# A change to a kernel

A Trainium2 kernel in Tile. Each change is traced through the code before it is run; then its result is given, and at the end why.

## The inputs

From the reference program:

~~~python
D_MODEL = 1024
BATCH = 1
SEQ = 512
DEPTH = 1
N_HEADS = 16
N_KV_HEADS = 2
GROUP = N_HEADS // N_KV_HEADS
HEAD_DIM = 64
WINDOW = 128
BLOCK = 128
ATTN_SCALE = 1.0 / math.sqrt(HEAD_DIM)
NEG_INF = -1e30
POOL_WINDOWS = (2, 4, 8, 16)
N_POOL_GROUPS = len(POOL_WINDOWS)
POOL_GROUP = 128
POOL_W = N_POOL_GROUPS * POOL_GROUP
Q_W = N_HEADS * HEAD_DIM
KV_W = N_KV_HEADS * HEAD_DIM
IN_W = Q_W + 2 * KV_W + POOL_W + 2 * D_MODEL
SPLITS = (Q_W, Q_W + KV_W, Q_W + 2 * KV_W, Q_W + 2 * KV_W + POOL_W, Q_W + 2 * KV_W + POOL_W + D_MODEL)
PEER_HEADS = 8
N_KEYS = 128
N_EXPERTS = N_KEYS * N_KEYS
D_KEY = 256
D_HALF = D_KEY // 2
PEER_TOPK = 16
PEER_CHUNK = 128
EPS = 1e-5
MIX_WIDTH = D_MODEL
ATTN_WIDTH = MIX_WIDTH // 2
ATTN_HEADS = ATTN_WIDTH // HEAD_DIM
SGU_WIDTH = MIX_WIDTH - ATTN_WIDTH
SGU_GROUP_DIM = 64
SGU_GROUPS = SGU_WIDTH // SGU_GROUP_DIM
SGU_CHUNK = 128
DILATED_PATTERNS = ((128, 1), (512, 4), (2048, 16))
BLOCK_Q = 128
ROPE_THETA = 500000.0
def setup_inputs(seed=0):
    out = dict(first_inputs(seed))
    for name, value in second_inputs(seed + 1).items():
        if name != "x":
            out[name + "_2"] = value
    return out
def setup_inputs(seed=0):
    import zlib
    import numpy as np
    out = dict(_drawn_inputs(seed))
    spreads = {}
    factors = {'attn_sinks': 5.386, 'sgu_ln_gain_2': 6.123, 'sgu_ln_bias_2': 33.727}
    for name, (base, spread) in spreads.items():
        noise = np.random.default_rng([zlib.crc32(name.encode()), seed]).standard_normal(out[name].shape)
        drawn = base * np.exp(spread * noise) if base else spread * noise
        out[name] = __import__('jax').numpy.asarray(drawn.astype(out[name].dtype))
    for name, factor in factors.items():
        out[name] = (out[name] * factor).astype(out[name].dtype)
    return out
~~~

## The kernel

This version passes the check below.

~~~python
from contextlib import ExitStack
import numpy as np
import concourse.bass as bass
import concourse.tile as tile
from concourse import mybir
from concourse._compat import with_exitstack
F32 = mybir.dt.float32
F32R = mybir.dt.float32r
BF16 = mybir.dt.bfloat16
I32 = mybir.dt.int32
U32 = mybir.dt.uint32
AF = mybir.ActivationFunctionType
OP = mybir.AluOpType
AX = mybir.AxisListType
PSUM = bass.MemoryType.PSUM
S = 512
D = 1024
NT = S // 128
ND = D // 128
NEG = -1e30
NPARK = 64
INV_FREQ = [1.0, 0.1939227432012558, 0.03760603070259094, 0.007292664609849453,
            0.0014142135623842478, 0.00027424818836152554, 5.3182957344688475e-05, 1.0313385246263351e-05]
TWO_PI = [6.28125, 0.0019378662109375, -2.562999725341797e-06, 3.968374517882012e-09]
PI_LO = 3.1415925
def row_bcast(ap, n):
    return bass.AP(tensor=ap.tensor, offset=ap.offset, ap=[[0, 128], [1, n]])
@with_exitstack
def body(ctx: ExitStack, tc: tile.TileContext, A: dict, out: bass.AP):
    nc = tc.nc
    V, SC, PE, GP, SY = nc.vector, nc.scalar, nc.tensor, nc.gpsimd, nc.sync
    const = ctx.enter_context(tc.tile_pool(name="const", bufs=1, reuse_waits="tile"))
    resid = ctx.enter_context(tc.tile_pool(name="resid", bufs=1, reuse_waits="tile"))
    sm = ctx.enter_context(tc.tile_pool(name="sm", bufs=8, reuse_waits="tile"))
    def cload(name, shape, dt=F32):
        t = const.tile(shape, dt, name="c_" + name)
        SY.dma_start(t, A[name])
        return t
    ident = cload("ident", [128, 128])
    b_in = cload("b_in", [128, 30])
    pool_scale = cload("pool_scale", [128, 4])
    eps = const.tile([128, 2], F32, name="eps")
    V.memset(eps[:, 0:1], 1e-5)
    V.memset(eps[:, 1:2], 1e-6)
    gn = ctx.enter_context(tc.tile_pool(name="gn", bufs=2, reuse_waits="tile"))
    def gain(name):
        g = gn.tile([128, D], F32, name="gain", tag="gain")
        SY.dma_start(g, row_bcast(A[name], D))
        return g
    hres = resid.tile([128, NT, D], F32, name="hres")
    def f(ap):
        return ap.bitcast(F32)
    def rstd_of(ss, n, which):
        sd = sm.tile([128, 1], F32, name="sd")
        SC.activation(sd, ss, AF.Sqrt, bias=eps[:, which:which + 1], scale=1.0 / n)
        r = sm.tile([128, 1], F32, name="rs")
        V.reciprocal(r, sd)
        return r
    def sumsq(junk_pool, x, n):
        junk = junk_pool.tile([128, n], BF16, name="junk", tag="junk", bufs=1)
        ss = sm.tile([128, 1], F32, name="ss")
        SC.activation(junk, x, AF.Square, accum_out=ss)
        return ss
    def split_psum(ps, hi, lo, scale=None):
        if scale is None:
            SC.activation(hi, ps, AF.Copy)
            V.tensor_tensor(lo, ps, f(hi), op=OP.subtract)
        else:
            SC.activation(hi, ps, AF.Copy, scale=scale)
            V.scalar_tensor_tensor(lo, ps, scale, f(hi), op0=OP.mult, op1=OP.subtract)
    wps = []
    def wload(src, shape):
        pool = wps[-1]
        raw = pool.tile(shape, F32, name="wraw", tag="wraw", bufs=3)
        SY.dma_start(raw, src)
        hi = pool.tile(shape, F32R, name="whi", tag="whi")
        SC.activation(hi, raw, AF.Copy)
        lo = pool.tile(shape, F32R, name="wlo", tag="wlo")
        V.tensor_tensor(lo, raw, f(hi), op=OP.subtract)
        return hi, lo
    def mm3(ps, ah, al, bh, bl, start, stop):
        PE.matmul(ps, lhsT=ah, rhs=bh, start=start, stop=False)
        PE.matmul(ps, lhsT=ah, rhs=bl, start=False, stop=False)
        PE.matmul(ps, lhsT=al, rhs=bh, start=False, stop=stop)
    def to_feature(pst, xs_of, hi, lo, nd=ND):
        for t in range(NT):
            xs = xs_of(t)
            sl = slice(t * 128, (t + 1) * 128)
            for c in range(nd // 4):
                ps = pst.tile([128, 4, 128], F32, name="tr", tag="tr")
                for k in range(4):
                    d = 4 * c + k
                    PE.transpose(ps[:, k, :], xs[:, d * 128:(d + 1) * 128], ident)
                split_psum(ps, hi[:, 4 * c:4 * c + 4, sl], lo[:, 4 * c:4 * c + 4, sl])
    def fm_block(ps, wh, wl, xh, xl, nk):
        for k in range(nk):
            mm3(ps, wh[:, k, :], wl[:, k, :], xh[:, k, :], xl[:, k, :], k == 0, k == nk - 1)
    def token_major(pmm, wname, ncol, nk, xh, xl, sink, group=2):
        cols = range(ncol) if isinstance(ncol, int) else ncol
        for c in cols:
            pss = [pmm.tile([128, 512], F32, name="mm", tag="mm") for _ in range(NT)]
            kp0 = 0
            while kp0 < nk // 2:
                kps = range(kp0, min(kp0 + (group if kp0 + group >= nk // 2 else 1), nk // 2))
                ws = {kp: wload(A[wname][c, kp], [128, 2, 512]) for kp in kps}
                for t in range(NT):
                    sl = slice(t * 128, (t + 1) * 128)
                    for kp in kps:
                        wh, wl = ws[kp]
                        for kk in range(2):
                            k = 2 * kp + kk
                            mm3(pss[t], xh[:, k, sl], xl[:, k, sl], wh[:, kk, :], wl[:, kk, :],
                                k == 0, k == nk - 1)
                    if kps[-1] == nk // 2 - 1:
                        sink(c, t, pss[t])
                kp0 = kps[-1] + 1
    with ExitStack() as st:
        wps.append(st.enter_context(tc.tile_pool(name="wpa", bufs=3, reuse_waits="tile")))
        ft = st.enter_context(tc.tile_pool(name="ft", bufs=2, reuse_waits="tile"))
        zq = st.enter_context(tc.tile_pool(name="zq", bufs=1, reuse_waits="tile"))
        pmm = st.enter_context(tc.tile_pool(name="pmm", bufs=4, space=PSUM, reuse_waits="tile"))
        pst = st.enter_context(tc.tile_pool(name="pst", bufs=2, space=PSUM, reuse_waits="tile"))
        psc = st.enter_context(tc.tile_pool(name="psc", bufs=1, space=PSUM, reuse_waits="tile"))
        xh = ft.tile([128, ND, S], F32R, name="xh", tag="fh")
        xl = ft.tile([128, ND, S], F32R, name="xl", tag="fl")
        poh = zq.tile([128, 4, S], F32R, name="poh")
        pol = zq.tile([128, 4, S], F32R, name="pol")
        with ExitStack() as s1:
            wk = s1.enter_context(tc.tile_pool(name="wkn", bufs=2, reuse_waits="tile"))
            g_mix = gain("g_mix")
            def xs_of(t):
                xt = hres[:, t, :]
                SY.dma_start(xt, A["x"][t * 128:(t + 1) * 128, :])
                r = rstd_of(sumsq(wk, xt, D), D, 0)
                xs = wk.tile([128, D], F32, name="xs")
                V.scalar_tensor_tensor(xs, xt, r, g_mix, op0=OP.mult, op1=OP.mult)
                return xs
            to_feature(pst, xs_of, xh, xl)
        def zblock(blk):
            wh, wl = wload(A["w_in"][blk], [128, ND, 128])
            ps = pmm.tile([128, S], F32, name="mm", tag="mm")
            fm_block(ps, wh, wl, xh, xl, ND)
            return ps
        with ExitStack() as s1:
            zp = s1.enter_context(tc.tile_pool(name="zp", bufs=1, reuse_waits="tile"))
            att = s1.enter_context(tc.tile_pool(name="att", bufs=2, reuse_waits="tile"))
            wk = s1.enter_context(tc.tile_pool(name="wkp", bufs=2, reuse_waits="tile"))
            mask = zp.tile([128, 256], F32, name="mask")
            SY.dma_start(mask, A["mask_swa"])
            sink = zp.tile([128, 16], F32, name="sink")
            SY.dma_start(sink, row_bcast(A["attn_sinks"], 16))
            recip = zp.tile([128, 4, 16], F32, name="recip")
            SY.dma_start(recip, A["pool_recip"])
            qT = zp.tile([128, 8, S], F32, name="qT")
            kT = zp.tile([128, S], F32, name="kT")
            vT = zp.tile([128, S], F32, name="vT")
            vtok = zp.tile([128, NT, 128], F32, name="vtok")
            for blk in [8, 9] + list(range(8)):
                ps = zblock(blk)
                b = b_in[:, blk:blk + 1]
                if blk < 8:
                    V.tensor_scalar(qT[:, blk, :], ps, b, 0.125, op0=OP.add, op1=OP.mult)
                else:
                    SC.activation(kT if blk == 8 else vT, ps, AF.Identity, bias=b)
            tps = pst.tile([128, 4, 128], F32, name="tr", tag="tr")
            for i in range(NT):
                PE.transpose(tps[:, i, :], vT[:, i * 128:(i + 1) * 128], ident)
            V.tensor_copy(vtok, tps)
            oh = ft.tile([128, ND, S], F32R, name="oh", tag="fh")
            ol = ft.tile([128, ND, S], F32R, name="ol", tag="fl")
            for i in range(NT):
                nk = 1 if i == 0 else 2
                k0 = (i + 1 - nk) * 128
                o = att.tile([128, D], F32, name="otok", bufs=1)
                for g in range(2):
                    sl = slice(64 * g, 64 * g + 64)
                    mx = sm.tile([128, 8], F32, name="mx")
                    sb = att.tile([128, 8, 256], F32, name="sb")
                    for h in range(8):
                        sp = psc.tile([128, 256], F32, name="sc", tag="sc")
                        PE.matmul(sp[:, :nk * 128], lhsT=qT[sl, h, i * 128:(i + 1) * 128],
                                  rhs=kT[sl, k0:k0 + nk * 128])
                        V.tensor_tensor_reduce(out=sb[:, h, :nk * 128], in0=sp[:, :nk * 128],
                                               in1=mask[:, 256 - nk * 128:], scale=1.0, scalar=-3.0e38,
                                               op0=OP.add, op1=OP.max, accum_out=mx[:, h:h + 1])
                    sk = sink[:, 8 * g:8 * g + 8]
                    m = sm.tile([128, 8], F32, name="m")
                    V.tensor_tensor(m, mx, sk, op=OP.max)
                    es = sm.tile([128, 8], F32, name="es")
                    V.tensor_tensor(es, sk, m, op=OP.subtract)
                    SC.activation(es, es, AF.Exp)
                    nm = sm.tile([128, 8], F32, name="nm")
                    V.tensor_scalar(nm, m, -1.0, None, op0=OP.mult)
                    sums = sm.tile([128, 8], F32, name="sums")
                    for h in range(8):
                        SC.activation(sb[:, h, :nk * 128], sb[:, h, :nk * 128], AF.Exp,
                                      bias=nm[:, h:h + 1], accum_out=sums[:, h:h + 1])
                    V.tensor_tensor(sums, sums, es, op=OP.add)
                    V.reciprocal(sums, sums)
                    po = psc.tile([128, 8, 64], F32, name="pv", tag="pv")
                    for hp in range(4):
                        tp = pst.tile([128, 4, 128], F32, name="tr", tag="tr")
                        pt = att.tile([128, 4, 128], F32, name="pt")
                        n = 0
                        for h in (2 * hp, 2 * hp + 1):
                            for k in range(nk):
                                PE.transpose(tp[:, n, :], sb[:, h, k * 128:(k + 1) * 128], ident)
                                n += 1
                        V.tensor_copy(pt[:, :n, :], tp[:, :n, :])
                        n = 0
                        for h in (2 * hp, 2 * hp + 1):
                            for k in range(nk):
                                PE.matmul(po[:, h, :], lhsT=pt[:, n, :], rhs=vtok[:, i + 1 - nk + k, sl],
                                          start=(k == 0), stop=(k == nk - 1))
                                n += 1
                    V.tensor_tensor(o[:, g * 512:(g + 1) * 512].rearrange("p (h d) -> p h d", h=8), po,
                                    sums[:, :, None].to_broadcast([128, 8, 64]), op=OP.mult)
                for c in range(2):
                    tp = pst.tile([128, 4, 128], F32, name="tr", tag="tr")
                    for k in range(4):
                        PE.transpose(tp[:, k, :], o[:, (4 * c + k) * 128:(4 * c + k + 1) * 128], ident)
                    split_psum(tp, oh[:, 4 * c:4 * c + 4, i * 128:(i + 1) * 128],
                               ol[:, 4 * c:4 * c + 4, i * 128:(i + 1) * 128])
            wgh, wgl = wload(A["w_pool_grp"], [128, 4, 128])
            for j in range(4):
                ps = zblock(10 + j)
                p = wk.tile([128, 16 + S], F32, name="pz")
                V.memset(p[:, :16], 0.0)
                SC.activation(p[:, 16:], ps, AF.Identity, bias=b_in[:, 10 + j:11 + j])
                prev, step = p, 1
                for lv in range(j + 1):
                    nx = wk.tile([128, 16 + S], F32, name="pw")
                    lo_ = 2 * step - 1
                    V.tensor_tensor(nx[:, lo_:], prev[:, lo_:], prev[:, lo_ - step:16 + S - step], op=OP.add)
                    prev, step = nx, 2 * step
                ad = wk.tile([128, S], F32, name="pad", bufs=1)
                V.scalar_tensor_tensor(ad[:, 16:], prev[:, 32:], 1.0 / step, p[:, 32:], op0=OP.mult, op1=OP.subtract)
                V.tensor_tensor(ad[:, :16], prev[:, 16:32], recip[:, j, :], op=OP.mult)
                V.tensor_tensor(ad[:, :16], ad[:, :16], p[:, 16:32], op=OP.subtract)
                ah = wk.tile([128, S], F32R, name="pah", bufs=1)
                al = wk.tile([128, S], F32R, name="pal", bufs=1)
                split_psum(ad, ah, al)
                ps = pmm.tile([128, S], F32, name="mm", tag="mm")
                mm3(ps, wgh[:, j, :], wgl[:, j, :], ah, al, True, True)
                split_psum(ps, poh[:, j, :], pol[:, j, :], pool_scale[:, j:j + 1])
        with ExitStack() as s1:
            mp = s1.enter_context(tc.tile_pool(name="mp", bufs=1, reuse_waits="tile"))
            wk = s1.enter_context(tc.tile_pool(name="wkm", bufs=2, reuse_waits="tile"))
            mh = mp.tile([128, ND, S], F32R, name="mh")
            ml = mp.tile([128, ND, S], F32R, name="ml")
            for c in range(8):
                sg = []
                for w in range(2):
                    ps = zblock(14 + 8 * w + c)
                    s_ = wk.tile([128, S], F32, name=f"sg{w}")
                    SC.activation(s_, ps, AF.Sigmoid, bias=b_in[:, 14 + 8 * w + c:15 + 8 * w + c])
                    sg.append(s_)
                wh, wl = wload(A["w_attn_up"][c], [128, ND, 128])
                ps = pmm.tile([128, S], F32, name="mm", tag="mm")
                fm_block(ps, wh, wl, oh, ol, ND)
                V.tensor_tensor(sg[0], sg[0], ps, op=OP.mult)
                wh, wl = wload(A["w_pool_up"][c], [128, 4, 128])
                ps = pmm.tile([128, S], F32, name="mm", tag="mm")
                fm_block(ps, wh, wl, poh, pol, 4)
                V.tensor_tensor(sg[1], sg[1], ps, op=OP.mult)
                V.tensor_tensor(sg[0], sg[0], sg[1], op=OP.add)
                split_psum(sg[0], mh[:, c, :], ml[:, c, :])
            def to_h(c, t, ps):
                sl = slice(c * 512, (c + 1) * 512)
                V.tensor_tensor(hres[:, t, sl], hres[:, t, sl], ps, op=OP.add)
            token_major(pmm, "w_o", 2, ND, mh, ml, to_h)
    with ExitStack() as st:
        wp = st.enter_context(tc.tile_pool(name="wpb", bufs=4, reuse_waits="tile"))
        wps.append(wp)
        keep = st.enter_context(tc.tile_pool(name="keep", bufs=1, reuse_waits="tile"))
        dram = st.enter_context(tc.tile_pool(name="dram", bufs=1, space=bass.MemoryType.DRAM))
        hp = st.enter_context(tc.tile_pool(name="hp", bufs=3, reuse_waits="tile"))
        gt = st.enter_context(tc.tile_pool(name="gt", bufs=4, reuse_waits="tile"))
        psh = st.enter_context(tc.tile_pool(name="psh", bufs=2, space=PSUM, reuse_waits="tile"))
        TD = S - 128
        TG = 16
        NG = TD // TG
        wdr = dram.tile([NG, 128, 128, TG], F32, name="wdr")
        park = dram.tile([max(NPARK, 1), 128, TD], F32, name="park")
        gff = gain("g_ffn")
        io = keep.tile([128, 128], F32, name="io")
        SY.dma_start(io, row_bcast(A["iota"], 128))
        xtok = keep.tile([128, D], F32, name="xtok")
        ix = keep.tile([128, 128], I32, name="ix")
        gw0 = keep.tile([128, 128], F32, name="gw0")
        xh = keep.tile([128, ND, S], F32R, name="x2h")
        xl = keep.tile([128, ND, S], F32R, name="x2l")
        with ExitStack() as s1:
            wk = s1.enter_context(tc.tile_pool(name="wk2", bufs=2, reuse_waits="tile"))
            pst = s1.enter_context(tc.tile_pool(name="pst2", bufs=2, space=PSUM, reuse_waits="tile"))
            def xs_of(t):
                xt = hres[:, t, :]
                r = rstd_of(sumsq(wk, xt, D), D, 0)
                xs = xtok if t == 0 else wk.tile([128, D], F32, name="xs")
                V.scalar_tensor_tensor(xs, xt, r, gff, op0=OP.mult, op1=OP.mult)
                return xs
            to_feature(pst, xs_of, xh, xl)
        def h_block(n):
            uh, ul = wload(A["u_cols"][n], [128, ND, 128])
            ps = psh.tile([128, TD], F32, name="hps", tag="hps")
            fm_block(ps, uh, ul, xh[:, :, 128:], xl[:, :, 128:], ND)
            hg = hp.tile([128, TD], F32, name="hg", tag="hg")
            SC.activation(hg, ps, AF.Gelu)
            return hg
        def park_blocks():
            for n in range(NPARK):
                SY.dma_start(park[n], h_block(n))
                yield
        def gather_steps():
            a = keep.tile([128, 128], F32, name="ga")
            for h in range(8):
                hs = slice(16 * h, 16 * h + 16)
                for s_ in range(16 * h, 16 * h + 16):
                    u = gt.tile([128, D], F32, name="gu", tag="gu")
                    GP.indirect_dma_start(out=u, out_offset=None, in_=A["u_experts"],
                                          in_offset=bass.IndirectOffsetOnAxis(ap=ix[:, s_:s_ + 1], axis=0))
                    V.tensor_tensor_reduce(out=u, in0=u, in1=xtok, scale=1.0, scalar=0.0,
                                           op0=OP.mult, op1=OP.add, accum_out=a[:, s_:s_ + 1])
                    yield
                SC.activation(a[:, hs], a[:, hs], AF.Gelu)
                V.tensor_tensor(a[:, hs], a[:, hs], gw0[:, hs], op=OP.mult)
                for s_ in range(16 * h, 16 * h + 16):
                    v = gt.tile([128, D], F32, name="gv", tag="gu")
                    GP.indirect_dma_start(out=v, out_offset=None, in_=A["v_experts"],
                                          in_offset=bass.IndirectOffsetOnAxis(ap=ix[:, s_:s_ + 1], axis=0))
                    V.scalar_tensor_tensor(hres[:, 0, :], v, a[:, s_:s_ + 1], hres[:, 0, :],
                                           op0=OP.mult, op1=OP.add)
                    yield
        parks = park_blocks()
        gathers = gather_steps()
        def spread(gen, n):
            for _ in range(n):
                next(gen, None)
        with ExitStack() as s1:
            rt = s1.enter_context(tc.tile_pool(name="rt", bufs=1, reuse_waits="tile"))
            pmm = s1.enter_context(tc.tile_pool(name="pmm2", bufs=2, space=PSUM, reuse_waits="tile"))
            psc = s1.enter_context(tc.tile_pool(name="psc2", bufs=2, space=PSUM, reuse_waits="tile"))
            psw = s1.enter_context(tc.tile_pool(name="psw", bufs=2, space=PSUM, reuse_waits="tile"))
            sv = rt.tile([128, NT, 16, 16], F32, name="sv")
            si = rt.tile([128, NT, 16, 16], U32, name="si")
            def top16(vals, idx, src, work):
                V.max(vals[:, 0:8], src)
                V.max_index(idx[:, 0:8], vals[:, 0:8], src)
                V.match_replace(work, vals[:, 0:8], src, -3.0e38)
                V.max(vals[:, 8:16], work)
                V.max_index(idx[:, 8:16], vals[:, 8:16], work)
            for hp_ in range(16):
                wh, wl = wload(A["w_query"][hp_], [128, ND, 128])
                ps = pmm.tile([128, S], F32, name="mm", tag="mm")
                fm_block(ps, wh, wl, xh, xl, ND)
                q2 = rt.tile([128, S], F32, name="q2", bufs=2)
                SC.activation(q2, ps, AF.Copy)
                sk = rt.tile([128, 128], F32, name="sk", bufs=2)
                SY.dma_start(sk, A["sub_keys"][hp_])
                ps = psc.tile([128, NT, 128], F32, name="sc", tag="sc")
                for t in range(NT):
                    PE.matmul(ps[:, t, :], lhsT=q2[:, t * 128:(t + 1) * 128], rhs=sk)
                sc = rt.tile([128, NT, 128], F32, name="rsc", bufs=3)
                SC.activation(sc, ps, AF.Copy)
                for t in range(NT):
                    tmp = rt.tile([128, 128], F32, name="rtmp", bufs=2)
                    top16(sv[:, t, hp_, :], si[:, t, hp_, :], sc[:, t, :], tmp)
            for t in range(NT):
                spread(parks, 2)
                sif = rt.tile([128, 16, 16], F32, name="sif", bufs=2)
                V.tensor_copy(sif, si[:, t])
                fv = rt.tile([128, 8, 16], F32, name="fv", bufs=2)
                fi = rt.tile([128, 8, 16], U32, name="fi", bufs=2)
                for h in range(8):
                    cand = rt.tile([128, 16, 16], F32, name="cand", bufs=2)
                    V.tensor_tensor(cand, sv[:, t, 2 * h, :, None].to_broadcast([128, 16, 16]),
                                    sv[:, t, 2 * h + 1, None, :].to_broadcast([128, 16, 16]), op=OP.add)
                    ctmp = rt.tile([128, 256], F32, name="ctmp", bufs=2)
                    top16(fv[:, h, :], fi[:, h, :], cand.rearrange("p a b -> p (a b)"), ctmp)
                spread(parks, 2)
                sel = []
                for w in range(2):
                    ab = rt.tile([128, 128], U32, name=f"ab{w}")
                    fif = fi.rearrange("p h s -> p (h s)")
                    if w == 0:
                        V.tensor_scalar(ab, fif, 4, None, op0=OP.logical_shift_right)
                    else:
                        V.tensor_scalar(ab, fif, 15, None, op0=OP.bitwise_and)
                    abf = rt.tile([128, 128], F32, name=f"abf{w}")
                    V.tensor_copy(abf, ab)
                    eq = rt.tile([128, 8, 16, 16], F32, name="eq")
                    eqf = eq.rearrange("p h s a -> p (h s) a")
                    V.tensor_tensor(eqf, abf[:, :, None].to_broadcast([128, 128, 16]),
                                    io[:, None, 0:16].to_broadcast([128, 128, 16]), op=OP.is_equal)
                    src = sif.rearrange("p (h w) a -> p h w a", w=2)[:, :, w, None, :].to_broadcast([128, 8, 16, 16])
                    V.tensor_tensor(eq, eq, src, op=OP.mult)
                    sl_ = rt.tile([128, 128], F32, name=f"sel{w}")
                    V.tensor_reduce(sl_, eqf, axis=AX.X, op=OP.add)
                    sel.append(sl_)
                gw = gw0 if t == 0 else rt.tile([128, 128], F32, name="gw")
                g3 = gw.rearrange("p (h s) -> p h s", h=8)
                V.tensor_tensor(g3, fv, fv[:, :, 0:1].to_broadcast([128, 8, 16]), op=OP.subtract)
                SC.activation(gw, gw, AF.Exp)
                gs = sm.tile([128, 8], F32, name="gs")
                V.tensor_reduce(gs, g3, axis=AX.X, op=OP.add)
                V.reciprocal(gs, gs)
                V.tensor_tensor(g3, g3, gs[:, :, None].to_broadcast([128, 8, 16]), op=OP.mult)
                if t == 0:
                    ixf = rt.tile([128, 128], F32, name="ixf")
                    V.scalar_tensor_tensor(ixf, sel[0], 128.0, sel[1], op0=OP.mult, op1=OP.add)
                    V.tensor_copy(ix, ixf)
                    continue
                tp = psw.tile([128, 4, 128], F32, name="wps", tag="wps")
                for k, y in enumerate((sel[0], sel[1], gw)):
                    PE.transpose(tp[:, k, :], y, ident)
                sT = rt.tile([128, 3, 128], F32, name="sT", bufs=2)
                SC.activation(sT, tp[:, 0:3, :], AF.Copy)
                nT = rt.tile([128, 3, 128], F32, name="nT", bufs=2)
                SC.activation(nT, tp[:, 0:3, :], AF.Copy, scale=-1.0)
                for q in range(128 // TG):
                    stg = rt.tile([128, 128, TG], F32, name="stg", bufs=2)
                    for c in range(TG // 8):
                        t8 = q * TG + 8 * c
                        oj = rt.tile([128, 8, 128], F32, name="oj", bufs=2)
                        V.tensor_tensor(oj, io[:, None, :].to_broadcast([128, 8, 128]),
                                        sT[:, 1, t8:t8 + 8, None].to_broadcast([128, 8, 128]), op=OP.is_equal)
                        for e in range(2):
                            ps = psw.tile([128, 4, 128], F32, name="wps", tag="wps")
                            for k in range(4):
                                tok = t8 + 4 * e + k
                                og = rt.tile([128, 128], F32, name="og", bufs=4)
                                if k < 2:
                                    V.tensor_scalar(og, io, sT[:, 0, tok:tok + 1], sT[:, 2, tok:tok + 1],
                                                    op0=OP.is_equal, op1=OP.mult)
                                else:
                                    SC.activation(og, io, AF.Abs, bias=nT[:, 0, tok:tok + 1])
                                    SC.activation(og, og, AF.Relu, scale=nT[:, 2, tok:tok + 1],
                                                  bias=sT[:, 2, tok:tok + 1])
                                PE.matmul(ps[:, k, :], lhsT=oj[:, 4 * e + k, :], rhs=og)
                            o = 8 * c + 4 * e
                            SC.activation(stg[:, :, o:o + 4].rearrange("p i t -> p t i"), ps, AF.Copy)
                    SY.dma_start(wdr[(t - 1) * (128 // TG) + q], stg)
                    spread(parks, 2)
        spread(parks, NPARK)
        dn = st.enter_context(tc.tile_pool(name="dn", bufs=2, reuse_waits="tile"))
        wd = st.enter_context(tc.tile_pool(name="wd", bufs=3, reuse_waits="tile"))
        psa = st.enter_context(tc.tile_pool(name="psa", bufs=1, space=PSUM, reuse_waits="tile"))
        acc = [[psa.tile([128, 512], F32, name=f"acc{t}{c}") for c in range(2)] for t in range(3)]
        raws, spl, hgs, hws, wts = {}, {}, {}, {}, {}
        def dload(kind, n):
            if n >= 128:
                return
            if kind == "u":
                if n < NPARK:
                    hg = hp.tile([128, TD], F32, name="hg", tag="hg")
                    SY.dma_start(hg, park[n])
                    hgs[n] = hg
                    return
                pool, src = wp, A["u_cols"][n].rearrange("p k j -> p (k j)")
            else:
                pool, src = wd, A["v_experts"][n * 128:(n + 1) * 128, :]
            raw = pool.tile([128, D], F32, name="wraw", tag="wraw", bufs=3)
            SY.dma_start(raw, src)
            raws[kind, n] = raw
        def dsplit(kind, n):
            if n >= 128 or (kind == "u" and n < NPARK):
                return
            pool = wp if kind == "u" else wd
            raw = raws.pop((kind, n))
            hi = pool.tile([128, D], F32R, name="whi", tag="whi")
            SC.activation(hi, raw, AF.Copy)
            lo = pool.tile([128, D], F32R, name="wlo", tag="wlo")
            V.tensor_tensor(lo, raw, f(hi), op=OP.subtract)
            spl[kind, n] = hi, lo
        def wtile(g):
            if g < 16:
                wt = dn.tile([128, NG, 8, TG], F32, name="wt")
                SY.dma_start(wt, wdr[:, :, 8 * g:8 * g + 8, :].rearrange("g j i t -> j g i t"))
                wts[g] = wt
        def h_stage(n):
            if n >= 128:
                return
            if n >= NPARK:
                uh, ul = [y.rearrange("p (k j) -> p k j", k=ND) for y in spl.pop(("u", n))]
                ps = psh.tile([128, TD], F32, name="hps", tag="hps")
                fm_block(ps, uh, ul, xh[:, :, 128:], xl[:, :, 128:], ND)
                hg = hp.tile([128, TD], F32, name="hg", tag="hg")
                SC.activation(hg, ps, AF.Gelu)
            else:
                hg = hgs.pop(n)
            hw = dn.tile([128, TD], F32, name="hw")
            V.tensor_tensor(hw.rearrange("p (g t) -> p g t", g=NG), hg.rearrange("p (g t) -> p g t", g=NG),
                            wts[n // 8][:, :, n % 8, :], op=OP.mult)
            hh = dn.tile([128, TD], F32R, name="hh")
            hl = dn.tile([128, TD], F32R, name="hl")
            split_psum(hw, hh, hl)
            hws[n] = hh, hl
        def v_stage(n):
            hh, hl = hws.pop(n)
            vh, vl = spl.pop(("v", n))
            for t in range(3):
                sl = slice(t * 128, (t + 1) * 128)
                for c in range(2):
                    cs = slice(c * 512, (c + 1) * 512)
                    mm3(acc[t][c], hh[:, sl], hl[:, sl], vh[:, cs], vl[:, cs], n == 0, n == 127)
        with tc.manual_schedule():
            wtile(0)
            for m in range(3):
                dload("u", m)
                dload("v", m)
            for m in range(2):
                dsplit("u", m)
                dsplit("v", m)
            dsplit("u", 2)
            h_stage(0)
            done = 0
            for n in range(128):
                if n % 8 == 0:
                    wtile(n // 8 + 1)
                dload("u", n + 4 if n >= 0 else 0)
                if n == 0:
                    dload("u", 3)
                dload("v", n + 3)
                dsplit("u", n + 3)
                dsplit("v", n + 2)
                want = int((n + 1) * 1.5) if n < NPARK else int(NPARK * 1.5 + (n + 1 - NPARK) * 2.5)
                spread(gathers, (want - done) // 2)
                h_stage(n + 1)
                v_stage(n)
                spread(gathers, want - done - (want - done) // 2)
                done = want
            spread(gathers, 256)
        for t in range(3):
            for c in range(2):
                cs = slice(c * 512, (c + 1) * 512)
                V.tensor_tensor(hres[:, t + 1, cs], hres[:, t + 1, cs], acc[t][c], op=OP.add)
    with ExitStack() as st:
        wps.append(st.enter_context(tc.tile_pool(name="wpc", bufs=4, reuse_waits="tile")))
        def xs_norm(t, g):
            xt = hres[:, t, :]
            r = rstd_of(sumsq(wk, xt, D), D, 1)
            xs = wk.tile([128, D], F32, name="xs")
            V.scalar_tensor_tensor(xs, xt, r, g, op0=OP.mult, op1=OP.mult)
            return xs
        with ExitStack() as s2:
            wk = s2.enter_context(tc.tile_pool(name="wk3", bufs=2, reuse_waits="tile"))
            ft = s2.enter_context(tc.tile_pool(name="ft3", bufs=1, reuse_waits="tile"))
            tk = s2.enter_context(tc.tile_pool(name="tk3", bufs=1, reuse_waits="tile"))
            s3 = s2.enter_context(ExitStack())
            att = s3.enter_context(tc.tile_pool(name="att3", bufs=2, reuse_waits="tile"))
            pmm = s2.enter_context(tc.tile_pool(name="pmm3", bufs=4, space=PSUM, reuse_waits="tile"))
            pst = s2.enter_context(tc.tile_pool(name="pst3", bufs=2, space=PSUM, reuse_waits="tile"))
            psc = s2.enter_context(tc.tile_pool(name="psc3", bufs=1, space=PSUM, reuse_waits="tile"))
            mask = tk.tile([128, 512], F32, name="mask_d")
            SY.dma_start(mask, A["mask_dil"])
            lng = tk.tile([128, 512], F32, name="lng")
            SY.dma_start(lng, row_bcast(A["sgu_g"], 512))
            lnb = tk.tile([128, 512], F32, name="lnb")
            SY.dma_start(lnb, row_bcast(A["sgu_b"], 512))
            wsT = tk.tile([128, 8, 128], F32, name="wsT")
            SY.dma_start(wsT, A["w_sp"])
            GP.affine_select(out=wsT, in_=wsT, pattern=[[0, 8], [1, 128]], compare_op=OP.is_ge, fill=0.0,
                             base=0, channel_multiplier=-1)
            bsp = tk.tile([128, 8], F32, name="bsp")
            SY.dma_start(bsp, A["b_sp"])
            pos_i = tk.tile([128, NT], I32, name="pos_i")
            SY.dma_start(pos_i, A["positions"])
            pos = tk.tile([128, NT], F32, name="pos")
            V.tensor_copy(pos, pos_i)
            ang = tk.tile([128, NT, 8], F32, name="ang")
            for j in range(8):
                V.tensor_scalar(ang[:, :, j], pos, INV_FREQ[j], None, op0=OP.mult)
            kk = tk.tile([128, NT, 8], F32, name="kk")
            V.tensor_scalar(kk, ang, 1.0 / (2 * np.pi), None, op0=OP.mult)
            V.tensor_scalar(kk, kk, 12582912.0, None, op0=OP.add)
            V.tensor_scalar(kk, kk, -12582912.0, None, op0=OP.add)
            for c_ in TWO_PI:
                V.scalar_tensor_tensor(ang, kk, -c_, ang, op0=OP.mult, op1=OP.add)
            V.tensor_scalar(ang, ang, PI_LO, -PI_LO, op0=OP.min, op1=OP.max)
            sin = tk.tile([128, NT, 1, 8], F32, name="sin")
            cos = tk.tile([128, NT, 1, 8], F32, name="cos")
            SC.activation(sin[:, :, 0, :], ang, AF.Sin)
            an = tk.tile([128, NT, 8], F32, name="an")
            V.tensor_scalar(an, ang, -1.0, None, op0=OP.mult)
            V.tensor_tensor(ang, ang, an, op=OP.max)
            V.tensor_scalar(ang, ang, -1.0, float(np.pi / 2), op0=OP.mult, op1=OP.add)
            SC.activation(cos[:, :, 0, :], ang, AF.Sin)
            xh = ft.tile([128, ND, S], F32R, name="x3h", tag="xh")
            xl = ft.tile([128, ND, S], F32R, name="x3l", tag="xl")
            gfin = gain("ln_final_g")
            gpre = gain("g_pre2")
            def xs_final(t):
                xt = hres[:, t, :]
                r = rstd_of(sumsq(wk, xt, D), D, 0)
                V.scalar_tensor_tensor(xt, xt, r, gfin, op0=OP.mult, op1=OP.mult)
                return xs_norm(t, gpre)
            to_feature(pst, xs_final, xh, xl)
            qk_T = [tk.tile([128, 4, S], F32, name=f"qkT{w}") for w in range(2)]
            va = tk.tile([128, NT, 512], F32, name="va")
            gu = tk.tile([128, NT, 512], F32, name="gu")
            gv = tk.tile([128, NT, 512], F32, name="gv")
            def proj(c, t, ps):
                if c < 2:
                    q = wk.tile([128, 8, 64], F32, name="qtok")
                    SC.activation(q, ps.rearrange("p (h d) -> p h d", h=8), AF.Copy,
                                  scale=0.125 if c == 0 else 1.0)
                    x1, x2 = q[:, :, 0:8], q[:, :, 8:16]
                    cb = cos[:, t].to_broadcast([128, 8, 8])
                    sb_ = sin[:, t].to_broadcast([128, 8, 8])
                    r1 = wk.tile([128, 8, 8], F32, name="r1")
                    r2 = wk.tile([128, 8, 8], F32, name="r2")
                    r3 = wk.tile([128, 8, 8], F32, name="r3")
                    r4 = wk.tile([128, 8, 8], F32, name="r4")
                    V.tensor_tensor(r1, x1, cb, op=OP.mult)
                    V.tensor_tensor(r2, x2, sb_, op=OP.mult)
                    V.tensor_tensor(r3, x2, cb, op=OP.mult)
                    V.tensor_tensor(r4, x1, sb_, op=OP.mult)
                    V.tensor_tensor(x1, r1, r2, op=OP.subtract)
                    V.tensor_tensor(x2, r3, r4, op=OP.add)
                    tp = pst.tile([128, 4, 128], F32, name="tr", tag="tr")
                    qf = q.rearrange("p h d -> p (h d)")
                    for k in range(4):
                        PE.transpose(tp[:, k, :], qf[:, k * 128:(k + 1) * 128], ident)
                    V.tensor_copy(qk_T[c][:, :, t * 128:(t + 1) * 128], tp)
                elif c == 2:
                    SC.activation(va[:, t, :], ps, AF.Copy)
                elif c == 3:
                    SC.activation(gu[:, t, :], ps, AF.Gelu)
                else:
                    y = gv[:, t, :]
                    SC.activation(y, ps, AF.Gelu)
                    st_ = sm.tile([128, 6], F32, name="bst")
                    V.bn_stats(st_, y)
                    ag = sm.tile([128, 2], F32, name="bag")
                    V.bn_aggr(ag, st_)
                    r = rstd_of(ag[:, 1:2], 1, 0)
                    V.tensor_scalar(y, y, ag[:, 0:1], r, op0=OP.subtract, op1=OP.mult)
                    V.tensor_tensor(y, y, lng, op=OP.mult)
                    V.tensor_tensor(y, y, lnb, op=OP.add)
            token_major(pmm, "w_in_2", 5, ND, xh, xl, proj)
            for g in range(8):
                ps = pmm.tile([128, NT, 64], F32, name="mm", tag="mm")
                sl = slice(64 * g, 64 * g + 64)
                PE.matmul(ps, lhsT=wsT[:, g, :], rhs=gv[:, :, sl])
                V.scalar_tensor_tensor(gu[:, :, sl], ps, bsp[:, g:g + 1], gu[:, :, sl], op0=OP.add, op1=OP.mult)
            ch = ft.tile([128, ND, S], F32R, name="ch", tag="xh")
            cl = ft.tile([128, ND, S], F32R, name="cl", tag="xl")
            gcat = gain("g_cat2")
            def cat_rows(t):
                xs = wk.tile([128, D], F32, name="xs")
                o = att.tile([128, 512], F32, name="otok")
                nk = t + 1
                N = nk * 128
                sb = att.tile([128, 8, 512], F32, name="sb", bufs=1)
                mx = sm.tile([128, 8], F32, name="mx")
                for h in range(8):
                    sl = slice(64 * (h % 2), 64 * (h % 2) + 64)
                    sp = psc.tile([128, 512], F32, name="sc", tag="sc")
                    PE.matmul(sp[:, :N], lhsT=qk_T[0][sl, h // 2, t * 128:(t + 1) * 128], rhs=qk_T[1][sl, h // 2, :N])
                    V.tensor_tensor_reduce(out=sb[:, h, :N], in0=sp[:, :N], in1=mask[:, 512 - N:], scale=1.0,
                                           scalar=-3.0e38, op0=OP.add, op1=OP.max, accum_out=mx[:, h:h + 1])
                nm = sm.tile([128, 8], F32, name="nm")
                V.tensor_scalar(nm, mx, -1.0, None, op0=OP.mult)
                sums = sm.tile([128, 8], F32, name="sums")
                for h in range(8):
                    SC.activation(sb[:, h, :N], sb[:, h, :N], AF.Exp, bias=nm[:, h:h + 1],
                                  accum_out=sums[:, h:h + 1])
                V.reciprocal(sums, sums)
                po = psc.tile([128, 8, 64], F32, name="pv", tag="pv")
                for h in range(8):
                    tp = pst.tile([128, 4, 128], F32, name="tr", tag="tr")
                    for k in range(nk):
                        PE.transpose(tp[:, k, :], sb[:, h, k * 128:(k + 1) * 128], ident)
                    pt = att.tile([128, 4, 128], F32, name="pt")
                    V.tensor_copy(pt[:, :nk, :], tp[:, :nk, :])
                    for k in range(nk):
                        PE.matmul(po[:, h, :], lhsT=pt[:, k, :], rhs=va[:, k, h * 64:(h + 1) * 64],
                                  start=(k == 0), stop=(k == nk - 1))
                V.tensor_tensor(o.rearrange("p (h d) -> p h d", h=8), po,
                                sums[:, :, None].to_broadcast([128, 8, 64]), op=OP.mult)
                for y, c in ((o, 0), (gu[:, t, :], 512)):
                    r = rstd_of(sumsq(wk, y, 512), 512, 1)
                    V.scalar_tensor_tensor(xs[:, c:c + 512], y, r, gcat[:, c:c + 512], op0=OP.mult, op1=OP.mult)
                return xs
            to_feature(pst, cat_rows, ch, cl)
            s3.close()
            gpm = gain("post_mix")
            yp = s2.enter_context(tc.tile_pool(name="yp", bufs=1, reuse_waits="tile"))
            yt = yp.tile([128, NT, D], F32, name="yt")
            def to_y(c, t, ps):
                SC.activation(yt[:, t, c * 512:(c + 1) * 512], ps, AF.Copy)
                if c == 1:
                    r = rstd_of(sumsq(wk, yt[:, t, :], D), D, 1)
                    V.scalar_tensor_tensor(yt[:, t, :], yt[:, t, :], r, gpm, op0=OP.mult, op1=OP.mult)
                    V.tensor_tensor(hres[:, t, :], hres[:, t, :], yt[:, t, :], op=OP.add)
            token_major(pmm, "w_out_2", 2, ND, ch, cl, to_y)
        with ExitStack() as s2:
            wk = s2.enter_context(tc.tile_pool(name="wk4", bufs=2, reuse_waits="tile"))
            ft = s2.enter_context(tc.tile_pool(name="ft4", bufs=1, reuse_waits="tile"))
            pmm = s2.enter_context(tc.tile_pool(name="pmm4", bufs=6, space=PSUM, reuse_waits="tile"))
            pst = s2.enter_context(tc.tile_pool(name="pst4", bufs=2, space=PSUM, reuse_waits="tile"))
            xh = ft.tile([128, ND, S], F32R, name="x4h", tag="x4h")
            xl = ft.tile([128, ND, S], F32R, name="x4l")
            gpre = gain("g_pf2")
            to_feature(pst, lambda t: xs_norm(t, gpre), xh, xl)
            gpf = gain("post_ffn")
            fh = ft.tile([128, 22, S], F32R, name="fh")
            fl = ft.tile([128, 22, S], F32R, name="fl")
            for c in range(22):
                wh, wl = wload(A["w_gate"][c], [128, ND, 128])
                ps = pmm.tile([128, S], F32, name="mm", tag="mm")
                fm_block(ps, wh, wl, xh, xl, ND)
                sg = wk.tile([128, S], F32, name="sg")
                SC.activation(sg, ps, AF.Silu)
                wh, wl = wload(A["w_up"][c], [128, ND, 128])
                ps = pmm.tile([128, S], F32, name="mm", tag="mm")
                fm_block(ps, wh, wl, xh, xl, ND)
                V.tensor_tensor(sg, sg, ps, op=OP.mult)
                split_psum(sg, fh[:, c, :], fl[:, c, :])
            yf = ft.tile([128, NT, D], F32, name="yf", tag="x4h")
            def to_f(c, t, ps):
                SC.activation(yf[:, t, c * 512:(c + 1) * 512], ps, AF.Copy)
                if c == 1:
                    r = rstd_of(sumsq(wk, yf[:, t, :], D), D, 1)
                    V.scalar_tensor_tensor(yf[:, t, :], yf[:, t, :], r, gpf, op0=OP.mult, op1=OP.mult)
                    V.tensor_tensor(yf[:, t, :], yf[:, t, :], hres[:, t, :], op=OP.add)
                    SY.dma_start(out[t * 128:(t + 1) * 128, :], yf[:, t, :])
            token_major(pmm, "w_down", 2, 22, fh, fl, to_f)
def _cols(w):
    k, n = w.shape
    return np.ascontiguousarray(w.reshape(k // 128, 128, n // 128, 128).transpose(2, 1, 0, 3))
def _rows(w):
    k, n = w.shape
    return np.ascontiguousarray(w.reshape(k // 256, 2, 128, n // 512, 512).transpose(3, 0, 2, 1, 4))
def _part(v):
    return np.ascontiguousarray(v.reshape(-1, 128).T)
def prepare(I):
    I = {k: np.asarray(v) for k, v in I.items()}
    A = {}
    A["x"] = I["x"].reshape(S, D)
    qperm = np.concatenate([np.concatenate([np.arange(64) + 64 * b, np.arange(64) + 64 * (b + 8)]) for b in range(8)])
    perm = np.concatenate([qperm, np.arange(1024, 3840)])
    A["w_in"] = _cols(I["w_in"][0][:, perm])
    A["b_in"] = _part(I["b_in"][0][perm])
    A["g_mix"] = I["ln_mix_g"][0]
    A["g_ffn"] = I["ln_ffn_g"][0]
    A["g_pre2"] = I["pre_mix_norm_2"][0]
    A["g_cat2"] = np.concatenate([I["attn_out_norm_2"][0], I["sgu_out_norm_2"][0]])
    A["g_pf2"] = I["pre_ffn_norm_2"][0]
    A["pool_scale"] = _part(I["pool_scale"][0])
    A["attn_sinks"] = I["attn_sinks"][0]
    A["w_attn_up"] = _cols(I["w_attn_up"][0])
    A["w_pool_grp"] = np.ascontiguousarray(I["w_pool_grp"][0].transpose(1, 0, 2))
    A["w_pool_up"] = _cols(I["w_pool_up"][0])
    A["w_o"] = _rows(I["w_o"][0])
    A["w_query"] = _cols(I["w_query"][0])
    A["sub_keys"] = I["sub_keys"][0].reshape(16, 128, 128).transpose(0, 2, 1)
    A["u_experts"] = I["u_experts"][0]
    A["u_cols"] = I["u_experts"][0].reshape(128, 128, ND, 128).transpose(0, 3, 2, 1)
    A["v_experts"] = I["v_experts"][0]
    A["ln_final_g"] = I["ln_final_g"]
    A["positions"] = _part(I["positions_2"][0])
    A["w_in_2"] = _rows(I["w_in_2"][0])
    A["sgu_g"] = I["sgu_ln_gain_2"][0]
    A["sgu_b"] = I["sgu_ln_bias_2"][0]
    A["w_sp"] = np.ascontiguousarray(I["sgu_w_spatial_2"][0].transpose(2, 0, 1))
    A["b_sp"] = np.ascontiguousarray(I["sgu_b_spatial_2"][0].T)
    A["w_out_2"] = _rows(I["w_out_2"][0])
    A["post_mix"] = I["post_mix_norm_2"][0]
    A["w_gate"] = _cols(I["w_gate_2"][0])
    A["w_up"] = _cols(I["w_up_2"][0])
    A["w_down"] = _rows(I["w_down_2"][0])
    A["post_ffn"] = I["post_ffn_norm_2"][0]
    A["ident"] = np.eye(128, dtype=np.float32)
    rel = np.arange(128)[:, None] - (np.arange(256)[None, :] - 128)
    A["mask_swa"] = np.where((rel >= 0) & (rel < 128), 0.0, NEG).astype(np.float32)
    dist = np.arange(128)[:, None] + 384 - np.arange(512)[None, :]
    mult = (((dist >= 0) & (dist <= 128)).astype(int) + ((dist >= 0) & (dist % 4 == 0))
            + ((dist >= 0) & (dist % 16 == 0)))
    A["mask_dil"] = np.where(mult > 0, np.log(np.maximum(mult, 1)), NEG).astype(np.float32)
    t1 = np.arange(1, 17)
    A["pool_recip"] = np.broadcast_to(np.stack([1.0 / np.minimum(t1, w) for w in (2, 4, 8, 16)])[None],
                                      (128, 4, 16)).astype(np.float32)
    A["iota"] = np.arange(128, dtype=np.float32)
    return {k: np.ascontiguousarray(v) for k, v in A.items()}
def kernel(**inputs):
    import concourse.bacc as _bacc
    from concourse.bass_utils import run_bass_kernel_spmd as _run
    nc = _bacc.Bacc("TRN2", target_bir_lowering=False, num_devices=1)
    arrays, aps = {}, {}
    for name, a in prepare(inputs).items():
        arrays[f"in_{name}_dram"] = a
        aps[name] = nc.dram_tensor(f"in_{name}_dram", a.shape, mybir.dt.from_np(a.dtype), kind="ExternalInput").ap()
    out = nc.dram_tensor("out_0_dram", (S, D), F32, kind="ExternalOutput").ap()
    with tile.TileContext(nc) as tc:
        body(tc, aps, out)
    r = _run(nc, [arrays], core_ids=[0])
    return r.results[0]["out_0_dram"].reshape(1, S, D)
~~~

## The check

Each version is built for the chip and then run in the instruction-level simulator with its race detector on. The run must end, and the outputs must be finite and agree with the reference within bounds. A version can fail by a data race, a semaphore race, a deadlock, NaN or inf, wrong values, a read of memory that it has not written, or a refusal by the build. The simulator fills memory that was never written with NaN and refuses most reads of bytes that still belong to an earlier tile. Tile gives a tile its slot at its first write; tiles of one tag take their slots in the order in which the code first writes them, while other ready work may be reordered; a deadlock over slots is found when the kernel is built.

## Change 1, to the kernel above

~~~diff
--- before.py
+++ after.py
@@ -118,7 +118,7 @@
         wps.append(st.enter_context(tc.tile_pool(name="wpa", bufs=3, reuse_waits="tile")))
         ft = st.enter_context(tc.tile_pool(name="ft", bufs=2, reuse_waits="tile"))
         zq = st.enter_context(tc.tile_pool(name="zq", bufs=1, reuse_waits="tile"))
-        pmm = st.enter_context(tc.tile_pool(name="pmm", bufs=4, space=PSUM, reuse_waits="tile"))
+        pmm = st.enter_context(tc.tile_pool(name="pmm", bufs=5, space=PSUM, reuse_waits="tile"))
         pst = st.enter_context(tc.tile_pool(name="pst", bufs=2, space=PSUM, reuse_waits="tile"))
         psc = st.enter_context(tc.tile_pool(name="psc", bufs=1, space=PSUM, reuse_waits="tile"))
         xh = ft.tile([128, ND, S], F32R, name="xh", tag="fh")
@@ -177,7 +177,7 @@
                     mx = sm.tile([128, 8], F32, name="mx")
                     sb = att.tile([128, 8, 256], F32, name="sb")
                     for h in range(8):
-                        sp = psc.tile([128, 256], F32, name="sc", tag="sc")
+                        sp = pmm.tile([128, 256], F32, name="sc", tag="mm")
                         PE.matmul(sp[:, :nk * 128], lhsT=qT[sl, h, i * 128:(i + 1) * 128],
                                   rhs=kT[sl, k0:k0 + nk * 128])
                         V.tensor_tensor_reduce(out=sb[:, h, :nk * 128], in0=sp[:, :nk * 128],
@@ -274,7 +274,7 @@
         wps.append(wp)
         keep = st.enter_context(tc.tile_pool(name="keep", bufs=1, reuse_waits="tile"))
         dram = st.enter_context(tc.tile_pool(name="dram", bufs=1, space=bass.MemoryType.DRAM))
-        hp = st.enter_context(tc.tile_pool(name="hp", bufs=3, reuse_waits="tile"))
+        hp = st.enter_context(tc.tile_pool(name="hp", bufs=4, reuse_waits="tile"))
         gt = st.enter_context(tc.tile_pool(name="gt", bufs=4, reuse_waits="tile"))
         psh = st.enter_context(tc.tile_pool(name="psh", bufs=2, space=PSUM, reuse_waits="tile"))
         TD = S - 128
@@ -429,7 +429,7 @@
                             for k in range(4):
                                 tok = t8 + 4 * e + k
                                 og = rt.tile([128, 128], F32, name="og", bufs=4)
-                                if k < 2:
+                                if k < 3:
                                     V.tensor_scalar(og, io, sT[:, 0, tok:tok + 1], sT[:, 2, tok:tok + 1],
                                                     op0=OP.is_equal, op1=OP.mult)
                                 else:
@@ -511,19 +511,16 @@
             for m in range(2):
                 dsplit("u", m)
                 dsplit("v", m)
-            dsplit("u", 2)
             h_stage(0)
             done = 0
             for n in range(128):
                 if n % 8 == 0:
                     wtile(n // 8 + 1)
-                dload("u", n + 4 if n >= 0 else 0)
-                if n == 0:
-                    dload("u", 3)
                 dload("v", n + 3)
-                dsplit("u", n + 3)
+                dload("u", n + 3)
+                dsplit("u", n + 2)
                 dsplit("v", n + 2)
-                want = int((n + 1) * 1.5) if n < NPARK else int(NPARK * 1.5 + (n + 1 - NPARK) * 2.5)
+                want = int((n + 1) * 1.25) if n < NPARK else int(NPARK * 1.25 + (n + 1 - NPARK) * 2.75)
                 spread(gathers, (want - done) // 2)
                 h_stage(n + 1)
                 v_stage(n)
@@ -548,7 +545,7 @@
             tk = s2.enter_context(tc.tile_pool(name="tk3", bufs=1, reuse_waits="tile"))
             s3 = s2.enter_context(ExitStack())
             att = s3.enter_context(tc.tile_pool(name="att3", bufs=2, reuse_waits="tile"))
-            pmm = s2.enter_context(tc.tile_pool(name="pmm3", bufs=4, space=PSUM, reuse_waits="tile"))
+            pmm = s2.enter_context(tc.tile_pool(name="pmm3", bufs=5, space=PSUM, reuse_waits="tile"))
             pst = s2.enter_context(tc.tile_pool(name="pst3", bufs=2, space=PSUM, reuse_waits="tile"))
             psc = s2.enter_context(tc.tile_pool(name="psc3", bufs=1, space=PSUM, reuse_waits="tile"))
             mask = tk.tile([128, 512], F32, name="mask_d")
@@ -655,7 +652,7 @@
                 mx = sm.tile([128, 8], F32, name="mx")
                 for h in range(8):
                     sl = slice(64 * (h % 2), 64 * (h % 2) + 64)
-                    sp = psc.tile([128, 512], F32, name="sc", tag="sc")
+                    sp = pmm.tile([128, 512], F32, name="sc", tag="mm")
                     PE.matmul(sp[:, :N], lhsT=qk_T[0][sl, h // 2, t * 128:(t + 1) * 128], rhs=qk_T[1][sl, h // 2, :N])
                     V.tensor_tensor_reduce(out=sb[:, h, :N], in0=sp[:, :N], in1=mask[:, 512 - N:], scale=1.0,
                                            scalar=-3.0e38, op0=OP.add, op1=OP.max, accum_out=mx[:, h:h + 1])
~~~

### Trace

1. Hunks in order.
   - `pmm` goes from `bufs=4` to 5: one more PSUM bank for tag `mm` in the first phase.
   - The first attention's score tile `sp` moves from `psc` tag `sc` to `pmm` tag `mm`, shape [128, 256].
   - `hp` goes from 3 to 4: one more `hg` slot of 384 × 4 = 1536 bytes per partition.
   - `if k < 3`: the third `og` of each four is built on the Vector engine instead of by two activations.
   - The manual loop: `dsplit("u", 2)` is removed, `u` is loaded at `n + 3` after `v` and split at `n + 2`, and the gather pacing changes to 1.25 and 2.75.
   - `pmm3` goes from 4 to 5, and the second attention's `sp` moves to its tag `mm`.

2. PSUM room, first phase. `psc` had tags `sc` and `pv` at `bufs=1`, two banks. `sc` has no remaining user in that scope, so `psc` holds only `pv`, [128, 8, 64] fp32 = 2 KiB, one bank. The sum is `mm` 5 + `tr` 2 + `pv` 1 = 8, where it was 4 + 2 + 2 = 8. The third phase has the same sum: `pmm3` 5, `pst3` 2, `psc3` 1. The skill's PSUM page gives eight banks per partition. Both scopes fill memory exactly and neither exceeds it.

3. Can the shared tag `mm` deadlock? First writes must follow code order, so the question is how many `mm` tiles are live at once in that order.
   - First phase: `zblock` for blocks 8, 9, 0 to 7, each read by one instruction; then 4 × 2 × 8 = 64 `sp` tiles, each finished by its own `tensor_tensor_reduce`; then the pool's `zblock(10 + j)` and its second `ps`. No tile waits on a later `mm` tile.
   - First trip, i=0, g=0: h=0 to 4 take five banks, and h=5 takes the bank of h=0 once its reduce has read it. The reduce needs `mask`, loaded earlier, and `sb`, which has two slots. The third `sb`, at i=1 g=0, needs the transposes of the first, which use `tr` and `pv`, not `mm`.
   - Last trip, i=3, g=1: the same, after which `zblock(10)` queues behind it. The attention reads nothing from the pool branch, so the later `zblock` cannot hold it up.
   - `token_major` for `w_o` keeps four tiles open, and `mm` now has five slots.

   Every release depends on earlier code only, so there is no cycle.

4. Same question for the third phase. `token_major(pmm, "w_in_2", 5, ...)` opens four tiles per c, and `proj` sinks each. The eight `g` products then take one tile each, followed by `cat_rows` with eight `sp` per t, then `w_out_2` with four again. At t=0 `sp` writes 128 columns, and at t=3 all 512, one bank. `proj` at c < 2 uses `tr` and no further `mm` tile. In code order the most held at once is four of five.

5. Do the row tiles collide now that `sp` rotates? In the third phase `sl = slice(64 * (h % 2), ...)` alternates operand partitions 0–63 and 64–127, so neighbouring matmuls sit on different row tiles. The PSUM page warns of two row tiles writing one bank and quadrant. Formerly one `sc` bank served every head, separated by the reduce. Now h=0 and h=1 hold different slots, hence different banks, because each `mm` slot is padded to a bank. Bank reuse, h=5 after h=0, waits for the reduce of h=0, which itself follows that matmul. No two concurrent writes share a bank.

6. Stale contents in a reused `mm` bank: at i=0 the matmul writes `sp[:, :128]` and the reduce reads `sp[:, :nk * 128]`, the same 128 columns. The call passes no `start` or `stop`, in a form its old tile also used. It is a lone product per tile rather than a group, and its bank has no other open accumulation. The Vector operand rule is met: `sp` is the only PSUM input, and `mask` is SBUF.

7. SBUF for `hp`, second phase, at the routing scope.
   - Outer pools: constants about 704, `hres` 16384, `sm` 11 tags × 8 × 32 = 2816, `gn` 8192, giving 28096.
   - `wpb`: 12288 + 16384 + 16384 = 45056. `keep`: 512 + 4096 + 512 + 512 + 16384 + 16384 + 512 = 38912. `hp`: 6144. `gt`: 16384. Running total 134592.
   - `rt`: `sv`, `si` 8192; `q2` 4096; `sk` 1024; `rsc` 6144; `rtmp` 1024; `sif` 2048; `fv`, `fi` 2048; `cand`, `ctmp` 4096; `ab`, `abf`, `sel` 3072; `eq` 8192; `gw`, `ixf` 1024; `sT`, `nT` 6144; `stg` 16384; `oj` 8192; `og` 2048. Sum 73728.
   - Total 208320 against about 208 KiB, so about 4,500 bytes remain.

   Later `dn` is 24576 + 9216 = 33792 and `wd` is 36864, which makes 205248. Both fit.

8. `k < 3`: `V.tensor_scalar(og, io, sT[:, 0, tok:tok+1], sT[:, 2, tok:tok+1], ...)` gives (iota == row) × weight. The activation form gives relu(w − w·|iota − row|), equal for integer rows and positive weight. Both scalars are fp32 SBUF columns, so they share a dtype. `nT` is still read at k=3. `sT` is written before both uses. The result does not change.

9. Loop, `hg` part. The prologue loads hg0–2 and `h_stage(0)` consumes hg0. At n=0 hg3 takes the fourth slot. At n=1 hg4 takes the slot of hg0, already consumed. At n=30 hg33 takes the slot of hg29, read by `h_stage(29)` at n=28. At n=60 hg63 is the last parked load. `h_stage(64)` at n=63 takes the slot of hg60, read at n=59. No load waits on later code.

10. Loop, unparked part. Is any `raws` or `spl` key popped before it exists? u64 is loaded at n=61 (`dload("u", n + 3)`), split at n=62 (`dsplit("u", n + 2)`) and popped by `h_stage(64)` at n=63. At the end, u127 is loaded at n=124, split at n=125 and used at n=126. The removed `dsplit("u", 2)` returned at once, since 2 < 64. At most two unsplit `u` raws exist against three slots, and splits n+1 and n+2 are live against four. For `v`, split n+2 reuses the slot of n−1, whose `v_stage(n - 1)` came in the previous trip. `v3` raw at n=0 reuses v0's, already split. No key is missing and no slot is awaited from later code.

11. `wtile`: n=8 writes `wt` 2 over `wt` 0, last read by `h_stage(7)` at n=6. `h_stage(8)` at n=7 reads `wt` 1, loaded at n=0.

12. Gather pacing: `want` is 1 at n=0, 80 at n=63, 82 at n=64 and 80 + 64 × 2.75 = 256 at n=127. The generator has 8 × 32 = 256 steps, and `spread(gathers, 256)` finishes any rest. Its order is internal: sixteen `u` dots, the Gelu, sixteen `v` updates. Each `gu` slot is freed by the Vector instruction right after its gather, so four slots suffice and a different pace cannot reorder the sums.

13. Weighing. No fault was reached. The riskiest new access is `sp` in tag `mm`, next to the four tiles of `token_major` and on alternating row tiles; it closes by `bufs=5` with one bank per slot and the reduce that ends each tile. The tightest resource is PSUM at exactly eight banks, followed, in the routing scope, by SBUF with about 4,500 bytes left. The forecast is a pass.

Verdict before the run: it passes the check (chance of passing: 91 in 100).

### Result

The version passed the check.

## Why change 1 passed

A near version deadlocked:

~~~text
DeadlockException: Deadlock detected!
Tile gain_15627 (needed by I-15628, InstDMACopy from kernel.py::48) is waiting for a slot of tag 'gain' (without tag= or offset=, a tile's tag is its name) of pool 'gn' (bufs=2); all of that tag's slots are held by gain_15625, gain_2776.
Tile whi_2565 (needed by I-2566, InstActivation from kernel.py::77) is waiting for a slot of tag 'whi' (without tag= or offset=, a tile's tag is its name) of pool 'wpa' (bufs=3); all of that tag's slots are held by whi_2499, whi_2529, whi_2559.
[cut]
~~~

From that version to this one:

~~~diff
--- before.py
+++ after.py
@@ -119,5 +119,5 @@
         ft = st.enter_context(tc.tile_pool(name="ft", bufs=2, reuse_waits="tile"))
         zq = st.enter_context(tc.tile_pool(name="zq", bufs=1, reuse_waits="tile"))
-        pmm = st.enter_context(tc.tile_pool(name="pmm", bufs=3, space=PSUM, reuse_waits="tile"))
+        pmm = st.enter_context(tc.tile_pool(name="pmm", bufs=5, space=PSUM, reuse_waits="tile"))
         pst = st.enter_context(tc.tile_pool(name="pst", bufs=2, space=PSUM, reuse_waits="tile"))
         psc = st.enter_context(tc.tile_pool(name="psc", bufs=1, space=PSUM, reuse_waits="tile"))
@@ -178,5 +178,5 @@
                     sb = att.tile([128, 8, 256], F32, name="sb")
                     for h in range(8):
-                        sp = psc.tile([128, 256], F32, name="sc", tag="sc", bufs=2)
+                        sp = pmm.tile([128, 256], F32, name="sc", tag="mm")
                         PE.matmul(sp[:, :nk * 128], lhsT=qT[sl, h, i * 128:(i + 1) * 128],
                                   rhs=kT[sl, k0:k0 + nk * 128])
@@ -546,5 +546,5 @@
             s3 = s2.enter_context(ExitStack())
             att = s3.enter_context(tc.tile_pool(name="att3", bufs=2, reuse_waits="tile"))
-            pmm = s2.enter_context(tc.tile_pool(name="pmm3", bufs=3, space=PSUM, reuse_waits="tile"))
+            pmm = s2.enter_context(tc.tile_pool(name="pmm3", bufs=5, space=PSUM, reuse_waits="tile"))
             pst = s2.enter_context(tc.tile_pool(name="pst3", bufs=2, space=PSUM, reuse_waits="tile"))
             psc = s2.enter_context(tc.tile_pool(name="psc3", bufs=1, space=PSUM, reuse_waits="tile"))
@@ -653,5 +653,5 @@
                 for h in range(8):
                     sl = slice(64 * (h % 2), 64 * (h % 2) + 64)
-                    sp = psc.tile([128, 512], F32, name="sc", tag="sc", bufs=2)
+                    sp = pmm.tile([128, 512], F32, name="sc", tag="mm")
                     PE.matmul(sp[:, :N], lhsT=qk_T[0][sl, h // 2, t * 128:(t + 1) * 128], rhs=qk_T[1][sl, h // 2, :N])
                     V.tensor_tensor_reduce(out=sb[:, h, :N], in0=sp[:, :N], in1=mask[:, 512 - N:], scale=1.0,
~~~

The place most easily broken is the number of PSUM slots behind `token_major`, which holds four tiles open at once: `pss = [pmm.tile([128, 512], F32, name="mm", tag="mm") for _ in range(NT)]`, with NT = 4. While `kp0 + group < nk // 2`, the loop takes one `kp` and runs all four `t` on it; `sink` comes only after the last `kp`. So for `w_o`, whose four weight pairs outnumber the three `whi` slots of `wpa`, all four tiles must be held together, and no weight pair is finished with before the fourth has a slot.

This version gives both pools `bufs=5`, and each moved `sp` is ended by its own `tensor_tensor_reduce`, so four slots can always become free.

The near version had `bufs=3` in both pools and kept two `sc` banks instead. Its fourth `mm` tile cannot get a slot, since the first three are released only after later weight pairs. Those pairs need `whi` slots, and the message shows all three of `wpa` held, and a gain load stuck too. The printed part names `whi` and `gain`; the `mm` line is likely in the cut part. `wpa` serves the first phase, whose only `token_major` call is the one for `w_o`. The tile numbers fit it: `whi` 2499, 2529 and 2559 are 30 apart, which is 6 numbers for a `wload` and 24 matmuls for one `kp`, and 2565 comes 6 later, as the last two `kp` are loaded together. So the three held tiles are the first three weight pairs and the fourth waits. The rule comes from the code's slot count and the message.

The trace in hindsight. Steps 3 and 4 decided it: four tiles open in `token_major`, five slots, and each `sp` released by its reduce. The near version's three slots confirm that count.

Step 12's 82 at n=64 recounts, since `int(64 * 1.25 + (64 + 1 - 64) * 2.75)` is int(82.75) = 82; its ends 1, 80 and 256 also recount. Step 7's sums 134592, 208320 and 205248 recount from its own items. The roughly 4,500 bytes that step 13 names are the room in the routing scope, and no step counts SBUF in the other phases, where the change adds none.

Step 6 rests partly on a guess, the unprinted defaults of `start` and `stop`. The pass settles, for the simulator, the doubts on slots, space and the loop's keys; the row-tile rule on a chip is not run.

To carry over. When PSUM banks are moved between tags, count the tiles that a loop opens together before its first release, here the four of `token_major`, and check that each added user of the tag is released by code written before the next request.
